# A change to a kernel

A Trainium2 kernel in Tile. Each change is traced through the code before it is run; then its result is given, and at the end why.

## The inputs

From the reference program:

~~~python
D_MODEL = 1024
BATCH = 1
SEQ = 256
DEPTH = 2
GRID_W = 64
CTX_LEN = 256
CHUNK = 64
N_MIXERS = 2
RET_HEADS = 4
RET_QK = D_MODEL
RET_V = 2 * D_MODEL
RET_DK = RET_QK // RET_HEADS
RET_DV = RET_V // RET_HEADS
RET_IN = 2 * RET_QK + 2 * RET_V
GLA_HEADS = 4
GLA_K = D_MODEL // 2
GLA_V = D_MODEL
GLA_DK = GLA_K // GLA_HEADS
GLA_DV = GLA_V // GLA_HEADS
GLA_GATE_RANK = 16
GLA_TAU = 16.0
GLA_IN = 2 * GLA_K + 2 * GLA_V + 2 * GLA_GATE_RANK
D_FF = ((8 * D_MODEL // 3 + 255) // 256) * 256
N_EXPERTS = 8
TOP_K = 2
D_FF_EXPERT = 7 * D_MODEL // 2
ROPE_BASE = 10000.0
EPS = 1e-6
N_RET = (DEPTH + 1) // 2
N_GLA = DEPTH // 2
kernel_name = 'hybrid_retention_gla_moe_prefix_dit'
_drawn_inputs = setup_inputs
def setup_inputs(seed: int = 0) -> dict:
    key = jax.random.key(seed)
    keys = iter(jax.random.split(key, 32))
    f32 = jnp.float32
    d = D_MODEL
    def nrm(shape, scale):
        return jax.random.normal(next(keys), shape, f32) * scale
    base_decay = jnp.log(-jnp.log1p(-(2.0 ** (-5.0 - jnp.arange(RET_HEADS, dtype=f32)))))
    return {
        'x': nrm((BATCH, SEQ, d), 1.0),
        'c': nrm((BATCH, d), 1.0),
        'ctx': nrm((BATCH, CTX_LEN, d), 1.0),
        'c_ctx': nrm((d,), 1.0),
        'ada_w': nrm((DEPTH, d, 6 * d), 0.5 * d ** -0.5),
        'ada_b': nrm((DEPTH, 6 * d), 0.02),
        'norm_mix_g': 1.0 + nrm((DEPTH, d), 0.02),
        'norm_ffn_g': 1.0 + nrm((DEPTH, d), 0.02),
        'final_g': 1.0 + nrm((d,), 0.02),
        'ret_w_in': nrm((N_RET, d, RET_IN), d ** -0.5),
        'ret_log_decay': base_decay[None, None, :] + nrm((N_RET, 2, RET_HEADS), 0.1),
        'ret_gn_w': 1.0 + nrm((N_RET, RET_V), 0.02),
        'ret_gn_b': nrm((N_RET, RET_V), 0.02),
        'ret_w_out': nrm((N_RET, RET_V, d), RET_V ** -0.5),
        'gla_w_in': nrm((N_GLA, d, GLA_IN), d ** -0.5),
        'gla_w_gate_up': nrm((N_GLA, 2, GLA_GATE_RANK, GLA_K), GLA_GATE_RANK ** -0.5),
        'gla_b_gate': nrm((N_GLA, 2, GLA_K), 0.1),
        'gla_norm_g': 1.0 + nrm((N_GLA, GLA_V), 0.02),
        'gla_w_out': nrm((N_GLA, GLA_V, d), GLA_V ** -0.5),
        'ffn_w_gate': nrm((N_RET, d, D_FF), d ** -0.5),
        'ffn_w_up': nrm((N_RET, d, D_FF), d ** -0.5),
        'ffn_w_down': nrm((N_RET, D_FF, d), D_FF ** -0.5),
        'moe_w_router': nrm((N_GLA, d, N_EXPERTS), d ** -0.5),
        'moe_w_gate': nrm((N_GLA, N_EXPERTS, d, D_FF_EXPERT), d ** -0.5),
        'moe_w_up': nrm((N_GLA, N_EXPERTS, d, D_FF_EXPERT), d ** -0.5),
        'moe_w_down': nrm((N_GLA, N_EXPERTS, D_FF_EXPERT, d), D_FF_EXPERT ** -0.5),
    }
def setup_inputs(seed=0):
    import zlib
    import numpy as np
    out = dict(_drawn_inputs(seed))
    spreads = {}
    factors = {'norm_mix_g': 3.826,
     'norm_ffn_g': 4.301,
     'final_g': 3.003,
     'ret_gn_w': 8.0,
     'ret_gn_b': 8.0,
     'gla_b_gate': 5.438,
     'gla_norm_g': 8.0}
    for name, (base, spread) in spreads.items():
        noise = np.random.default_rng([zlib.crc32(name.encode()), seed]).standard_normal(out[name].shape)
        drawn = base * np.exp(spread * noise) if base else spread * noise
        out[name] = jnp.asarray(drawn.astype(out[name].dtype))
    for name, factor in factors.items():
        out[name] = (out[name] * factor).astype(out[name].dtype)
    return out
~~~

## The kernel

This version passes the check below. Parts that the changes do not touch are left out, as marked.

~~~python
from contextlib import ExitStack
from itertools import chain
import concourse.bass as bass
import concourse.tile as tile
from concourse import mybir
from concourse._compat import with_exitstack
F32 = mybir.dt.float32
F32R = mybir.dt.float32r
AF = mybir.ActivationFunctionType
OP = mybir.AluOpType
P = 128
D = 1024
KT = D // P
NTOK = 512
DFF = 2816
EPS = 1e-6
BUFS = {"raw": 3, "wlo": 3, "whi": 4}
STREAMS = ((0, slice(256, 512)), (1, slice(0, 256)))
@with_exitstack
def tile_hybrid(ctx: ExitStack, tc: tile.TileContext, a, out):
    nc = tc.nc
    cp = ctx.enter_context(tc.tile_pool(name="cp", bufs=1))
    wp = ctx.enter_context(tc.tile_pool(name="wp", bufs=3))
    state = {"pieces": 2}
    def held(ends=None):
        order = ExitStack()
        for ins in ends or state.get("hold", ()):
            order.enter_context(tc.issue_after(ins))
        return order
    def slot(kind, dt=F32R):
        n = state[kind] = state.get(kind, 0) + 1
        pool, more = state.get("more", {}).get(kind, (None, 0))
        where = next(state["plan"][kind], None) if "plan" in state else None
# ... lines 34 to 40 left out
    def wraw(src):
        k = src.shape[1]
        v = slot("raw", F32)[:, :k * src.shape[2]].rearrange("p (k n) -> p k n", k=k)
        nc.sync.dma_start(v, src)
        return v
    def wsplit(src):
        if state.get("ready"):
            return state["ready"].pop(0)
        raw = wraw(src)
        k, n = src.shape[1:]
        hi, lo = (slot(kind)[:, :k * n].rearrange("p (k n) -> p k n", k=k) for kind in ("whi", "wlo"))
        with held():
            step = k // state["pieces"]
            for ks in (slice(i, i + step) for i in range(0, k, step)):
                nc.scalar.copy(hi[:, ks], raw[:, ks])
                nc.vector.tensor_sub(lo[:, ks], raw[:, ks], hi[:, ks].bitcast(F32))
# ... lines 57 to 60 left out
        nc.tensor.matmul(ps, lh, rh, start=first, stop=False)
        nc.tensor.matmul(ps, lh, rl, start=False, stop=False)
        nc.tensor.matmul(ps, ll, rh, start=False, stop=last)
    tp = ctx.enter_context(tc.tile_pool(name="tp", bufs=3))
    pro = ExitStack()
    pr = pro.enter_context(tc.tile_pool(name="pr", bufs=1, reuse_waits="tile"))
    tokens = [pr.tile([P, 2, D], F32, name=n) for n in ("tok_ctx", "tok_lat")]
    base = cp.tile([P, 131], F32, name="base")
    junk = pr.tile([P, D], F32, name="junk")
# ... lines 70 to 84 left out
    nc.scalar.dma_start(ld, a["ret_log_decay"][0].unsqueeze(0).to_broadcast([P, 2, 4]))
# ... lines 86 to 90 left out
    nc.vector.memset(inv, 1.0 / D)
# ... lines 92 to 97 left out
    hl = ap.tile([P, KT, NTOK], F32R, tag="hl", name="hl")
    vecT = cp.tile([P, 128], F32, name="vecT")
    wrt = cp.tile([P, KT, 8], F32, name="wrt")
# ... lines 101 to 103 left out
    mods = [cp.tile([P, 48, 2], F32, name=f"mod{i}") for i in range(2)]
    def new_ps(name="ps", bufs=None, tag="ps"):
        return state["pp"].tile([P, 512], F32, tag=tag, name=name, bufs=bufs or state["banks"])
    def gain(layer, which, base_col, A=None, ks=slice(0, KT)):
        A = A or cp.tile([P, KT, 2], F32, name=f"A{layer}{which}")
        n = ks.stop - ks.start
        g = vecT[:, base_col + ks.start:base_col + ks.stop].unsqueeze(2).to_broadcast([P, n, 2])
        sc = mods[layer][:, which * 24 + 8 + ks.start:which * 24 + 8 + ks.stop, :]
        nc.vector.scalar_tensor_tensor(A[:, ks, :], sc, 1.0, g, OP.add, OP.mult)
        return A
    def ada_raw(layer, c, hf):
        return wraw(rows(a["ada_w"][layer], hf * 512, 512, c * 512, 512))
    def ada_cols(layer, c0, n):
        ada_flush()
        ps = new_ps("psada")
        raw = wraw(rows(a["ada_w"][layer], 0, D, c0, n))
        for k in range(KT):
            g = 32 * (k % 4)
            nc.tensor.matmul(ps[g:g + 32, :n], cT[:, k, :], raw[:, k, :], start=k < 4, stop=k >= 4)
        ada_end(layer, c0, n, ps)
    def ada_chunk(layer, c):
        ada_flush()
        ps = new_ps("psada")
        for hf in range(2):
            raw = (state.get("ada_raw") or [ada_raw(layer, c, hf)]).pop(0)
            for k in range(4):
                nc.tensor.matmul(ps[32 * k:32 * k + 32, :], cT[:, hf * 4 + k, :], raw[:, k, :],
                                 start=hf == 0, stop=hf == 1)
        ada_end(layer, c * 512, 512, ps)
    def ada_end(layer, c0, n, ps):
        parts = []
        for i in range(0, n, 256):
            parts.append(tp.tile([P, 256], F32, tag="acc", name="part", bufs=2))
            nc.scalar.copy(parts[-1], ps[:, i:i + 256])
        def finish():
# ... lines 139 to 142 left out
            b = adabT[:, layer * 48 + r:layer * 48 + r + k].unsqueeze(2).to_broadcast([P, k, 2])
            nc.vector.tensor_tensor(mods[layer][:, r:r + k, :],
                                    ps2[:, 0:2 * k].rearrange("p (m s) -> p m s", s=2), b, OP.add)
        state["ada"] = finish
    def ada_flush():
        if state.get("ada"):
            state.pop("ada")()
    class Norm:
        def __init__(self, layer, which, A, stream):
            self.layer, self.which, self.A, (self.s, self.sl) = layer, which, A, stream
# ... lines 153 to 182 left out
        def spread(self):
# ... lines 184 to 186 left out
            nc.scalar.copy(self.r, ps)
        def apply(self, *kts):
            s, sl = self.s, self.sl
            A = self.A() if callable(self.A) else self.A
            for kt in kts:
                tmp = tp.tile([P, 256], F32, tag="half", name="tmp")
                B = mods[self.layer][:, self.which * 24 + kt, s:s + 1]
                nc.vector.scalar_tensor_tensor(tmp, xs[s][:, kt, :], A[:, kt, s:s + 1], self.r, OP.mult, OP.mult)
                nc.scalar.activation(hh[:, kt, sl], tmp, AF.Identity, bias=B)
                nc.vector.scalar_tensor_tensor(hl[:, kt, sl], tmp, B, hh[:, kt, sl].bitcast(F32), OP.add, OP.subtract)
# ... lines 197 to 202 left out
    class Boundary:
        def __init__(self, layer, which, base_col, order):
            A = []
            def get():
                if not A:
                    A.append(gain(layer, which, base_col))
                return A[0]
            self.order = order
            self.first, self.second = (Norm(layer, which, get, st) for st in order)
# ... lines 212 to 232 left out
    def add_gated(mt, ps, layer, which, streams, off=0):
        for s, sl in streams:
            g = mods[layer][:, which * 24 + 16 + mt, s:s + 1]
            nc.vector.scalar_tensor_tensor(xs[s][:, mt, :], ps[:, sl.start - off:sl.stop - off], g, xs[s][:, mt, :],
                                           OP.mult, OP.add)
    with ExitStack() as ph:
        p0 = ExitStack()
        state["pp"] = p0.enter_context(tc.tile_pool(name="pp", bufs=8, space=bass.MemoryType.PSUM))
        state["banks"] = 8
        ps = new_ps("psv")
# ... lines 243 to 246 left out
        for st, t in zip(STREAMS[::-1], tokens):
# ... lines 248 to 251 left out
            norms[-1].root(ss, 1.0 / D)
        for kt in range(KT):
# ... lines 254 to 257 left out
            nc.scalar.copy(xs[1][:, kt, :], ps[:, 0:256])
            nc.vector.tensor_copy(xs[0][:, kt, :], ps[:, 256:512])
        lat, cx = STREAMS
        def vectors():
            ps = new_ps("psv2")
            nc.tensor.transpose(ps[:, 128:224], adab, ident[:96, :96])
            nc.scalar.copy(adabT, ps[:, 128:224])
            nc.tensor.transpose(ps[:, 0:128], vec, ident)
            nc.scalar.copy(vecT, ps[:, 0:128])
        A = cp.tile([P, KT, 2], F32, name="A00")
        for n in norms:
            n.A = A
        def modulate(q):
            ada_flush()
            gain(0, 0, 16, A, slice(2 * q, 2 * q + 2))
# ... lines 273 to 282 left out
        retention(tc, nc, a, locals(), new_ps, wsplit, wraw, rows, mm3, add_gated, ada_chunk)
# ... lines 284 to 301 left out
def retention(tc, nc, a, env, new_ps, wsplit, wraw, rows, mm3, add_gated, ada_chunk):
    hh, hl, vecT, ident, cp, tp, epsc = (env[k] for k in ("hh", "hl", "vecT", "ident", "cp", "tp", "epsc"))
    w_in = a["ret_w_in"][0]
    w_out = a["ret_w_out"][0]
    with ExitStack() as ph:
# ... lines 307 to 329 left out
        def split(src, hi, lo):
            nc.scalar.copy(hi, src)
            nc.vector.tensor_sub(lo, src, hi.bitcast(F32))
        def pair(shape, tag):
            return [rp.tile([P] + shape, F32R, tag=tag + n, name=tag + n) for n in "hl"]
        def qk_proj(h):
            res = []
            for which, c0 in (("q", h * 256), ("k", 3072 + h * 256)):
                wh, wl = wsplit(rows(w_in, 0, D, c0, 256))
                th, tl = pair([2, NTOK], which)
                for dt in range(2):
                    ps = new_ps()
                    ms = slice(dt * 128, dt * 128 + 128)
                    for kt in range(KT):
                        mm3(ps, wh[:, kt, ms], wl[:, kt, ms], hh[:, kt, :], hl[:, kt, :], kt == 0, kt == KT - 1)
                    split(ps[:, 0:256], th[:, dt, 0:256], tl[:, dt, 0:256])
# ... lines 346 to 349 left out
                    cos, sin = (x.to_broadcast([P, 4, 64]) for x in (cos, sin))
                    nc.scalar.copy(sw[0:64], src[64:128])
                    nc.scalar.copy(sw[64:128], src[0:64])
# ... lines 353 to 355 left out
                    split(t, *(x[:, dt, 256:512].rearrange("p (r c) -> p r c", r=4) for x in (th, tl)))
                res.append((th, tl))
            return res
        def scores(q, k, dm, cm):
            pc, pl = pair([2, NTOK], "pc"), pair([2, 256], "pl")
# ... lines 361 to 374 left out
        def v_steps(h, v, n=2):
            pss = [new_ps() for _ in range(4)]
            step = KT // n
            for kt in range(KT):
# ... lines 379 to 381 left out
                for tt in range(4):
                    ts = slice(tt * 128, tt * 128 + 128)
                    mm3(pss[tt], hh[:, kt, ts], hl[:, kt, ts], wh[:, k, :], wl[:, k, :], kt == 0, kt == KT - 1)
# ... lines 385 to 387 left out
        def new_v():
            return pair([4, 512], "v")
# ... lines 390 to 420 left out
        def g_proj(h):
            g = [rp.tile([P, NTOK], F32, tag="g", name="g", bufs=4) for _ in range(4)]
            for hf in range(2):
                wh, wl = wsplit(rows(w_in, 0, D, 1024 + h * 512 + hf * 256, 256))
                for m in range(2):
                    ps = new_ps()
                    ms = slice(m * 128, m * 128 + 128)
                    for kt in range(KT):
                        mm3(ps, wh[:, kt, ms], wl[:, kt, ms], hh[:, kt, :], hl[:, kt, :], kt == 0, kt == KT - 1)
                    nc.scalar.activation(g[hf * 2 + m], ps, AF.Silu)
            return g
        def gated(h, o, g):
            oh, ol = [], []
            for ft in range(4):
# ... lines 435 to 446 left out
                nc.scalar.copy(oh[ft], u)
                nc.vector.tensor_sub(ol[ft], *(x.rearrange("p (t n) -> p t n", t=4) for x in (u, oh[ft].bitcast(F32))))
            return oh, ol
        def out_proj(h, oh, ol):
            ws = [wsplit(rows(w_out, h * 512 + hf * 256, 256, 0, D)) for hf in range(2)]
# ... lines 452 to 484 left out
        ada_chunk(0, 4)
        for h in range(4):
            if h < 3:
                g = g_proj(h)
                o = pv(pc, pl, v)
                ada_chunk(0, (5, 9, 7)[h])
# ... lines 491 to 494 left out
                ada_chunk(0, (8, 6, 10)[h])
# ... lines 496 to 498 left out
            else:
                o = pv(pc, pl, v)
                g = g_proj(h)
                ada_chunk(0, 11)
# ... lines 503 to 505 left out
def ffn(tc, nc, a, env, new_ps, wsplit, rows, mm3, add_gated):
    ada_chunk = env["ada_chunk"]
    hh, hl, tp = (env[k] for k in ("hh", "hl", "tp"))
    wg, wu, wd = (a["ffn_w_" + n][0] for n in ("gate", "up", "down"))
    with ExitStack() as ph:
        fp = ph.enter_context(tc.tile_pool(name="fp", bufs=2, reuse_waits="tile"))
        nc.sync.dma_start(env["wrt"], a["moe_w_router"][0].rearrange("(k p) e -> p k e", p=P))
        def up(c):
            gh, gl = wsplit(rows(wg, 0, D, c * 256, 256))
            uh, ul = wsplit(rows(wu, 0, D, c * 256, 256))
# ... lines 516 to 518 left out
            for part, cols in enumerate([slice(0, 256), slice(256, 512)] if c == 0 else [slice(0, 512)]):
                for m in range(2):
                    ms = slice(m * 128, m * 128 + 128)
                    pg, pu = banks[m]
                    for n, (ps, wh, wl) in enumerate(((pg, gh, gl), (pu, uh, ul))):
                        for kt in range(KT):
                            mm3(ps[:, cols], wh[:, kt, ms], wl[:, kt, ms], hh[:, kt, cols], hl[:, kt, cols],
# ... lines 526 to 531 left out
                    nc.scalar.copy(ah[:, m, cols], t)
                    nc.vector.tensor_sub(al[:, m, cols], t, ah[:, m, cols].bitcast(F32))
            return ah, al
        def down(cs, acts):
            ws = [wsplit(rows(wd, c * 256, 256, 0, D)) for c in cs]
# ... lines 537 to 553 left out
        for c in range(n):
# ... lines 555 to 557 left out
            if c < 10:
                ada_chunk(1, c)
# ... lines 560 to 563 left out
def gla(tc, nc, a, env, new_ps, wsplit, rows, mm3, add_gated):
    hh, hl, tp, vecT, ident, epsc = (env[k] for k in ("hh", "hl", "tp", "vecT", "ident", "epsc"))
# ... lines 566 to 568 left out
    with ExitStack() as ph:
# ... lines 570 to 578 left out
        rr = env["ap"].tile([P, KT, 256], F32, tag="x1", name="rr")
        v0 = gp.tile([P, 4, 512], F32, name="v0")
        slot = env["slot"]("raw", F32)
# ... lines 582 to 586 left out
        for d in range(2):
            for g in (0, 32, 64):
                nc.gpsimd.dma_start(wup[g + 16 * d:g + 16 * d + 16, d, :], a["gla_w_gate_up"][0, d])
            nc.gpsimd.dma_start(wup[96:98, d, :], a["gla_b_gate"][0, d:d + 1, :].to_broadcast([2, 512]))
# ... lines 591 to 607 left out
        def k_proj(ws, dst, cols, after=None):
            for p, (wh, wl) in enumerate(ws):
                ps = new_ps()
                for m in range(2):
                    ms = slice(m * 128, m * 128 + 128)
                    for kt in range(KT):
                        mm3(ps[:, m * 256:m * 256 + 256], wh[:, kt, ms], wl[:, kt, ms], hh[:, kt, cols],
                            hl[:, kt, cols], kt == 0, kt == KT - 1)
# ... lines 616 to 618 left out
                nc.scalar.copy(dst[:, 2 * p:2 * p + 2, :].rearrange("p h t -> p (h t)"), ps)
        def q_proj(p):
            wh, wl = wsplit(rows(w_in, 0, D, p * 256, 256))
            ps = new_ps()
            for m in range(2):
                ms = slice(m * 128, m * 128 + 128)
                for kt in range(KT):
                    mm3(ps[:, m * 256:m * 256 + 256], wh[:, kt, ms], wl[:, kt, ms], hh[:, kt, lat], hl[:, kt, lat],
# ... lines 627 to 646 left out
        def scores(p, res):
# ... lines 648 to 659 left out
            for lv, s in enumerate((128, 64, 32, 16, 8, 4, 2, 1)):
# ... lines 661 to 666 left out
                bm = B[:, :, :, 0, s - 1:s].to_broadcast([P, 2, n, s])
                cm = C[:, :, :, 1, 0:1].to_broadcast([P, 2, n, s])
# ... lines 669 to 682 left out
                if s == 128:
                    nc.scalar.copy(po.rearrange("p h j t -> p (h j t)"), ps)
                else:
                    nc.vector.copy_predicated(pd.rearrange("p h j t -> p (h j) t"),
                                              masks[:, lv - 1, :].unsqueeze(1).to_broadcast([P, 4, 128]),
# ... lines 688 to 693 left out
            for h in range(2):
# ... lines 695 to 700 left out
                nc.scalar.copy(pc[:, h, :, :].rearrange("p j t -> p (j t)"), ps)
            res.extend((pd, po, pc))
        def v_proj(p, res):
# ... lines 704 to 706 left out
            for hf in range(2):
                wh, wl = wsplit(rows(w_in, hf * 512, 512, 2048 + p * 512, 512))
                for k in range(4):
                    kt = hf * 4 + k
                    for tt in range(4):
                        ts = slice(tt * 128, tt * 128 + 128)
                        mm3(pss[tt], hh[:, kt, ts], hl[:, kt, ts], wh[:, k, :], wl[:, k, :], kt == 0, kt == KT - 1)
                    yield
            for tt in range(4):
                nc.scalar.copy(v[:, tt, :], pss[tt])
        def r_proj(p, res):
            r = rr[:, 4 * p:4 * p + 4, :]
            res.append(r)
            for hf in range(2):
                wh, wl = wsplit(rows(w_in, 0, D, 512 + p * 512 + hf * 256, 256))
                ps = new_ps()
                for m in range(2):
                    ms = slice(m * 128, m * 128 + 128)
                    for kt in range(KT):
                        mm3(ps[:, m * 256:m * 256 + 256], wh[:, kt, ms], wl[:, kt, ms], hh[:, kt, lat], hl[:, kt, lat],
                            kt == 0, kt == KT - 1)
                    yield
                nc.scalar.copy(r[:, 2 * hf:2 * hf + 2, :], ps.rearrange("p (m t) -> p m t", m=2))
        def pv(p, pd, po, pc, v):
            os = [t[:, 2 * p:2 * p + 2, :] for t in (q, kl)]
            ss = gc.tile([P, 4], F32, tag="ss", name="ss", bufs=2)
            for it in range(2):
# ... lines 734 to 741 left out
                for h in range(2):
                    nc.scalar.copy(os[it][:, h, :], ps[:, h * 256:h * 256 + 256])
# ... lines 744 to 747 left out
        def normed(os, ss):
# ... lines 749 to 756 left out
            nc.vector.tensor_tensor(u, u, r, OP.mult)
            nc.vector.tensor_scalar(u, u, -0.5, 1.5, OP.mult, OP.add)
            nc.vector.tensor_tensor(r, r, u, OP.mult)
            for it in range(2):
                nc.vector.tensor_tensor(os[it], os[it], r[:, 2 * it:2 * it + 2].unsqueeze(2).to_broadcast([P, 2, 256]), OP.mult)
            return os
        def gated(p, o, r):
            with tc.issue_after(last[0]):
                nc.scalar.activation(r, r, AF.Silu)
            oh, ol = (hh[:, 4 * p:4 * p + 4, i:i + 256] for i in (0, 256))
            for h in range(2):
                ps = new_ps()
                u = tp.tile([P, NTOK], F32, tag="sq", bufs=2, name="u")
                for m in range(2):
                    for it in range(2):
                        nc.tensor.transpose(ps[:, m * 256 + it * 128:m * 256 + it * 128 + 128],
                                            o[it][:, h, m * 128:m * 128 + 128], ident)
                    ft = 2 * h + m
                    i = 80 + 4 * p + ft
                    nc.vector.scalar_tensor_tensor(u[:, m * 256:m * 256 + 256], ps[:, m * 256:m * 256 + 256],
                                                   vecT[:, i:i + 1], r[:, ft, :], OP.mult, OP.mult)
                uv = u.rearrange("p (m t) -> p m t", m=2)
                nc.scalar.copy(oh[:, 2 * h:2 * h + 2, :], uv)
                nc.vector.tensor_sub(ol[:, 2 * h:2 * h + 2, :], uv, oh[:, 2 * h:2 * h + 2, :].bitcast(F32))
            return oh, ol
        def out_proj(p, oh, ol, then=None):
            ws = [wsplit(rows(w_out, p * 512 + hf * 256, 256, 0, D)) for hf in range(2)]
            if then:
                then(-1)
            for mt in range(KT):
                ps = new_ps()
                ms = slice(mt * 128, mt * 128 + 128)
                for ft in range(4):
                    wh, wl = ws[ft // 2]
                    mm3(ps[:, :256], wh[:, ft % 2, ms], wl[:, ft % 2, ms], oh[:, ft, :], ol[:, ft, :], ft == 0, ft == 3)
                add_gated(mt, ps, 1, 0, STREAMS[:1], off=256)
                if then:
                    then(mt)
                yield
        wk = [wsplit(rows(w_in, 0, D, 1536 + p * 256, 256)) for p in range(2)]
        run(k_proj(wk, kl, lat, env["edge2"].after))
        wa = env["wraw"](rows(w_in, 0, D, 3072, 32))
        wh = env["slot"]("whi")
        wh, wl = (wh[:, i:i + 768].rearrange("p (k c n) -> p k c n", k=KT, c=3) for i in (0, 768))
        wa = wa.unsqueeze(2).to_broadcast([P, KT, 3, 32])
        nc.scalar.copy(wh, wa)
        nc.vector.tensor_sub(wl, wa, wh.bitcast(F32))
        wh, wl = (t.rearrange("p k c n -> p k (c n)") for t in (wh, wl))
        wuh = gp.tile([98, 2, 512], F32R, name="wuh")
        aT = gp.tile([98, NTOK], F32R, name="aT")
        state = env["state"]
        state["hold"] = env["edge2"].second.ends
        with env["held"]():
            nc.scalar.copy(wuh, wup)
            nc.vector.scalar_tensor_tensor(wuh[64:98], wuh[64:98].bitcast(F32), env["base"][64:98, 130:131], wup[64:98],
                                           OP.mult, OP.add)
            for i in range(2):
                nc.scalar.copy(aT[96:98, i * 256:i * 256 + 256], one[96:98, :])
        def a_proj(cols):
            ps = new_ps()[0:96, 0:256]
            for kt in range(KT):
                mm3(ps, wh[:, kt, :], wl[:, kt, :], hh[:, kt, cols], hl[:, kt, cols], kt == 0, kt == KT - 1)
            nc.scalar.copy(aT[0:96, cols], ps)
            nc.vector.tensor_sub(aT[32:64, cols], ps[32:64, :], aT[32:64, cols].bitcast(F32))
        a_proj(lat)
        gates(lat, (257, 257))
        cumulate()
        run(q_proj(0))
        state.pop("hold")
        run(k_proj(wk, kc, slice(0, 256)))
        a_proj(slice(0, 256))
        gc = ph.enter_context(tc.tile_pool(name="gc", bufs=1, reuse_waits="tile"))
        v, r, s0, s1 = [], [], [], []
        def context_gates():
            gates(slice(0, 256), (0, 1))
            yield
        weave(chain(q_proj(1), context_gates(), v_proj(0, v), r_proj(0, r)), scores(0, s0), 15, 11)
        level = scores(1, s1)
        next(level)
        o = pv(0, *s0, v[0])
# ... lines 837 to 843 stand in the diff
    return tail
def moe(tc, nc, a, out, env, new_ps, wsplit, rows, mm3):
    hh, ap, tp, ident, mods = (env[k] for k in ("hh", "ap", "tp", "ident", "mods"))
    xT = env["xs"][0]
    wrt = env["wrt"]
    E, FE, FC = 8, 3584, 512
    NC = FE // FC
    lat = slice(256, 512)
    wg, wu, wd = (a["moe_w_" + n][0] for n in ("gate", "up", "down"))
    def sel(w, e):
        return w[e] if isinstance(e, int) else w[bass.ds(e, 1), :, :].rearrange("e k n -> (e k) n")
    with ExitStack() as ph:
        mp = ph.enter_context(tc.tile_pool(name="mp", bufs=1, reuse_waits="tile"))
# ... lines 857 to 869 stand in the diff
        w3 = mp.tile([P, 4, 2], F32, name="w3")
        def rstd(parts):
            m, t, r, u = (w3[:, i, :] for i in range(4))
            if len(parts) > 1:
                nc.vector.tensor_tensor(m, *parts, OP.add)
            nc.vector.tensor_scalar(m, m if len(parts) > 1 else parts[0], 1.0 / D, EPS, OP.mult, OP.add)
            nc.scalar.activation(t, m, AF.Sqrt)
            nc.vector.reciprocal(r, t)
            nc.vector.tensor_tensor(u, m, r, OP.mult)
            nc.vector.tensor_tensor(u, u, r, OP.mult)
            nc.vector.tensor_scalar(u, u, -0.5, 1.5, OP.mult, OP.add)
            nc.vector.tensor_tensor(r, r, u, OP.mult)
            return r
        def spread_row(col, dst):
            ps = new_ps()
            for k in range(4):
                nc.tensor.matmul(ps[:, k * 128:k * 128 + 128], col(k).to_broadcast([P, P]), ident, start=True, stop=True)
            nc.scalar.copy(dst, ps if len(dst.shape) == 2 else ps.rearrange("p (a n) -> p a n", a=dst.shape[1]))
        us = [new_ps() for _ in range(2)]
        ss = mp.tile([P, 2, 2], F32, name="ss")
        def route(kt):
            for tt in range(2):
                nc.tensor.matmul(us[tt][:, 0:E], xT[:, kt, tt * 128:tt * 128 + 128], aw[:, kt, :],
                                 start=kt == 0, stop=kt == KT - 1)
        def turn_tokens(q):
            for tt in range(2):
                ps = new_ps()
                for k in range(4):
                    nc.tensor.transpose(ps[:, k * 128:k * 128 + 128],
                                        xT[:, q * 4 + k, tt * 128:tt * 128 + 128], ident)
                junk = tp.tile([P, NTOK], F32, tag="sq", bufs=2, name="junk")
# ... lines 901 to 928 stand in the diff
        r = rstd([ss[:, 0, :], ss[:, 1, :]])
# ... lines 930 to 937 stand in the diff
                t = tp.tile([P, NTOK], F32, tag="sq", bufs=2, name="t")
                tv, xv, hv, lv = (v.rearrange("p (a n) -> p a n", a=2)
                                  for v in (t, xl[:, tt, qs], th[:, tt, qs], tl[:, tt, qs]))
                nc.vector.scalar_tensor_tensor(tv, xv, r[:, tt:tt + 1], A_b[q].rearrange("p (a n) -> p a n", a=2), OP.mult, OP.mult)
                nc.vector.tensor_tensor(tv, tv, B_b[q].rearrange("p (a n) -> p a n", a=2), OP.add)
                i = nc.scalar.copy(hv, tv)
                state["hold"] = [i.ins, nc.vector.tensor_sub(lv, tv, hv.bitcast(F32)).ins]
        gt = mp.tile([P, 2, E, E], F32, name="gt")
        eq = mp.tile([P, 2, E, E], F32, name="eq")
        selm = mp.tile([P, 2, E], F32, name="selm")
        gate = mp.tile([P, 2, E], F32, name="gate")
        mx = mp.tile([P, 2], F32, name="mx")
        other = lg.unsqueeze(2).to_broadcast([P, 2, E, E])
        mine = lg.unsqueeze(3).to_broadcast([P, 2, E, E])
        nc.vector.tensor_tensor(gt, other, mine, OP.is_gt)
        nc.vector.tensor_tensor(eq, other, mine, OP.is_equal)
        nc.vector.tensor_tensor(eq, eq, tri.unsqueeze(1).to_broadcast([P, 2, E, E]), OP.mult)
        nc.vector.tensor_tensor(gt, gt, eq, OP.add)
        nc.vector.tensor_reduce(selm, gt, mybir.AxisListType.X, OP.add)
        nc.vector.tensor_scalar(selm, selm, 1.5, None, OP.is_lt)
        pos = mp.tile([P, 2, E], F32, name="pos")
        ps = new_ps()
        nc.tensor.matmul(ps[:, 0:8], upper, selm[:, 0, :], start=True, stop=True)
        nc.tensor.matmul(ps[:, 8:16], one, selm[:, 0, :], start=True, stop=False)
        nc.tensor.matmul(ps[:, 8:16], upper, selm[:, 1, :], start=False, stop=True)
        pv = pos.rearrange("p t e -> p (t e)")
        nc.vector.scalar_tensor_tensor(pv, ps[:, 0:16], 1.0, selm.rearrange("p t e -> p (t e)"), OP.add, OP.mult)
        nc.vector.tensor_scalar(pv, pv, -1.0, None, OP.add)
        hidden(0)
        cmax = mp.tile([1, 1], F32, name="cmax")
        cint = mp.tile([1, 1], mybir.dt.int32, name="cint")
        def late():
            env["ada_flush"]()
            ps = new_ps()
            nc.tensor.matmul(ps[:, 0:8], one, selm[:, 0, :], start=True, stop=False)
            nc.tensor.matmul(ps[:, 0:8], one, selm[:, 1, :], start=False, stop=True)
            nc.vector.tensor_reduce(cmax, ps[0:1, 0:8], mybir.AxisListType.X, OP.max)
            nc.vector.tensor_copy(cint, cmax)
            nc.vector.tensor_reduce(mx, lg, mybir.AxisListType.X, OP.max)
            nc.vector.tensor_tensor(gate, lg, mx.unsqueeze(2).to_broadcast([P, 2, E]), OP.subtract)
            nc.scalar.activation(gate, gate, AF.Exp)
            nc.vector.tensor_tensor(gate, gate, selm, OP.mult)
            nc.vector.tensor_reduce(mx, gate, mybir.AxisListType.X, OP.add)
            nc.vector.reciprocal(mx, mx)
            nc.vector.tensor_tensor(gate, gate, mx.unsqueeze(2).to_broadcast([P, 2, E]), OP.mult)
            for hf in range(2):
                spread_row(lambda k: mods[1][:, 40 + 4 * hf + k, 0:1], g2b[:, hf * 512:hf * 512 + 512])
        env["p0"].close()
        env["state"]["pp"] = ph.enter_context(tc.tile_pool(name="pm", bufs=8, space=bass.MemoryType.PSUM, reuse_waits="tile"))
        env["state"]["banks"] = 6
        xs = [hh]
        GG = ap.tile([P, KT, 256], F32R, tag="x0", name="GG")
        def gather(p_col, g_col, n, eng=nc.scalar.copy):
            w = n * 128
            odd = state["pair"] = 1 - state.get("pair", 1)
            if not odd and len(xs) < 2:
                xs.append(ap.tile([P, KT, NTOK], F32R, tag="hl", name="xb"))
            G = GG[:, 4 * odd:4 * odd + 2, 0:w].rearrange("p t (e s) -> p t e s", e=n)
            GT = GG[:, 4 * odd + 2:4 * odd + 2 + n, :].rearrange("p e (t s) -> p e t s", t=2)
            gs = xp.tile([P, n], F32, tag="gs", name="gs")
            xh, xw = (xs[1 - odd][:, :, i:i + w].rearrange("p k (e s) -> p k e s", e=n) for i in (0, 256))
            def onehot():
                for tt in range(2):
                    for e in range(n):
                        nc.vector.tensor_scalar(G[:, tt, e, :], iota, p_col(tt, e), None, OP.is_equal)
            def turned():
                ps = new_ps()
                for e in range(n):
                    for tt in range(2):
                        nc.tensor.matmul(ps[:, e:e + 1], G[:, tt, e, :].bitcast(F32), g_col(tt, e),
                                         start=tt == 0, stop=tt == 1)
                nc.vector.tensor_copy(gs, ps[:, 0:n])
                ps = new_ps()
                for e in range(n):
                    for tt in range(2):
                        c = (e * 2 + tt) * 128
                        nc.tensor.transpose(ps[:, c:c + 128], G[:, tt, e, :].bitcast(F32), ident)
                nc.scalar.copy(GT, ps[:, 0:n * 256].rearrange("p (e t s) -> p e t s", e=n, t=2))
            def piece(kt):
                ps = new_ps()
                ks = slice(kt * 128, kt * 128 + 128)
                for o, src in ((0, th), (w, tl)):
                    for tt in range(2):
                        nc.tensor.matmul(ps[:, o:o + w], src[:, tt, ks], G[:, tt].rearrange("p e s -> p (e s)"),
                                         start=tt == 0, stop=tt == 1)
                nc.scalar.copy(xh[:, kt].rearrange("p e s -> p (e s)"), ps[:, 0:w])
                eng(xw[:, kt].rearrange("p e s -> p (e s)"), ps[:, w:2 * w])
            pieces = [onehot] + [lambda kt=kt: piece(kt) for kt in range(KT)] + [turned]
            return pieces, [(xh[:, :, e, :], xw[:, :, e, :], gs[:, e:e + 1], GT[:, e]) for e in range(n)]
        def part(w, k, n):
            return w[:, k, n * 512:n * 512 + 512]
        def up(e, c, xh, xw, mid=()):
            pss = []
            for w in (wg, wu):
                ps = new_ps()
                for hf in range(2):
                    wh, wl = wsplit(rows(sel(w, e), hf * 512, 512, c * FC, FC))
                    for k in range(4):
                        kt = hf * 4 + k
                        mm3(ps, xh[:, kt, :], xw[:, kt, :], wh[:, k, :], part(wl, k, 0), kt == 0, kt == KT - 1)
                    if mid and w is wg and hf == 0:
                        mid[0]()
                pss.append(ps)
                t = tp.tile([P, NTOK], F32, tag="sq", bufs=2, name="t") if w is wg else t
                if w is wg:
                    nc.scalar.activation(t, ps, AF.Silu)
                else:
                    nc.vector.tensor_tensor(t, t, ps, OP.mult)
            return t
        def turn(t):
            ps = new_ps()
            for k in range(4):
                nc.tensor.transpose(ps[:, k * 128:k * 128 + 128], t[:, k * 128:k * 128 + 128], ident)
            ah = xp.tile([P, 4, P], F32R, tag="ah", name="ah")
            al = xp.tile([P, 4, P], F32R, tag="al", name="al")
            pv = ps.rearrange("p (k s) -> p k s", k=4)
            nc.scalar.copy(ah, pv)
            nc.vector.tensor_sub(al, pv, ah.bitcast(F32))
            return ah, al
        def down(e, c, ah, al, y):
            for hf in range(2):
                wh, wl = wsplit(rows(sel(wd, e), c * FC + hf * 256, 256, 0, D))
                for k in range(2):
                    ft = hf * 2 + k
                    for nh in range(2):
                        ns = slice(nh * 512, nh * 512 + 512)
                        mm3(y[nh], ah[:, ft, :], al[:, ft, :], wh[:, k, ns], part(wl, k, nh),
                            c == 0 and ft == 0, c == NC - 1 and ft == 3)
        def scale(y, gs):
            yh, yl = (yy[:, 4 * i:4 * i + 4, :] for i in range(2))
            for nh in range(2):
                ns, rs = slice(nh * 512, nh * 512 + 512), slice(2 * nh, 2 * nh + 2)
                t = tp.tile([P, NTOK], F32, tag="sq", bufs=2, name="t")
                nc.vector.scalar_tensor_tensor(t, y[nh], gs, g2b[:, ns], OP.mult, OP.mult)
                t = t.rearrange("p (a n) -> p a n", a=2)
                nc.scalar.copy(yh[:, rs, :], t)
                nc.vector.tensor_sub(yl[:, rs, :], t, yh[:, rs, :].bitcast(F32))
            return yh, yl
        def scatter(GT, ys, tt, nh):
# ... lines 1077 to 1080 left out
            nc.vector.tensor_tensor(xl[:, tt, ns], xl[:, tt, ns], ps, OP.add)
# ... lines 1082 to 1088 left out
        def gathered(e):
            pieces, res = gather(lambda tt, i: pos[:, tt, e + i:e + i + 1], lambda tt, i: gate[:, tt, e + i:e + i + 1], 2,
                                 nc.scalar.copy)
# ... lines 1092 to 1098 left out
        yy = ap.tile([P, KT, 256], F32R, tag="x1", name="yy")
# ... lines 1100 to 1103 left out
        items = [(e, c) for e in range(E) for c in range(NC)]
        prev, y = None, None
        for e, c in items:
# ... lines 1107 to 1109 left out
            if e % 2 == 1 and c == 1 and e + 1 < E:
                todo += gathered(e + 1)
            if prev is None:
                t = up(e, c, ex[e][0], ex[e][1], [rest])
                state.pop("hold")
# ... lines 1115 to 1126 left out
        down(E - 1, NC - 1, *turn(prev[2]), y)
        for p in todo + scattered(E - 1, y):
            p()
        env["state"].pop("more")
        many = nc.values_load(cint[0:1, 0:1], min_val=0, max_val=256)
        with tc.If(many > 128):
            nc.vector.tensor_scalar(pos, pos, -128.0, None, OP.add)
            with tc.For_i(0, E, 1) as e:
# ... lines 1135 to 1144 left out
                for t in (pos, gate):
                    r = mp.tile([P, 2, E], F32, tag="rot", name="rot")
                    nc.vector.tensor_copy(r[:, :, 0:E - 1], t[:, :, 1:E])
                    nc.vector.tensor_copy(r[:, :, E - 1:E], t[:, :, 0:1])
                    nc.vector.tensor_copy(t, r)
        slot = env["slot"]
        fg = slot("raw", F32)[:, :D]
        nc.scalar.dma_start(fg, a["final_g"].unsqueeze(0).to_broadcast([P, D]))
        for tt in range(2):
            sq = slot("raw", F32)[:, :D]
            nc.scalar.activation(sq, xl[:, tt, :], AF.Square, accum_out=ss[:, 0, tt:tt + 1])
        r = rstd([ss[:, 0, :]])
        for tt in range(2):
            o = slot("raw", F32)[:, :D]
            nc.vector.scalar_tensor_tensor(o, xl[:, tt, :], r[:, tt:tt + 1], fg, OP.mult, OP.mult)
# ... lines 1160 to 1179 left out
    for at, t in ((0, np.arange(4)), (4, np.arange(64))):
# ... lines 1181 to 1214 left out
~~~

## The check

Each version is built for the chip and then run in the instruction-level simulator with its race detector on. The run must end, and the outputs must be finite and agree with the reference within bounds. A version can fail by a data race, a semaphore race, a deadlock, NaN or inf, wrong values, a read of memory that it has not written, or a refusal by the build. The simulator fills memory that was never written with NaN and refuses most reads of bytes that still belong to an earlier tile. Tile gives a tile its slot at its first write; tiles of one tag take their slots in the order in which the code first writes them, while other ready work may be reordered; a deadlock over slots is found when the kernel is built.

## Change 1, to the kernel above

~~~diff
--- before.py
+++ after.py
@@ -837,7 +837,12 @@
         weave(chain(v_proj(1, v), r_proj(1, r)), level, 12, 8)
         g = [gated(0, normed(*o), r[0])]
         o = pv(1, *s1, v[1])
+        spare = env["ap"].tile([P, 2, 2048], F32, tag="hl", name="spare")
+        state["spare"] = [lambda i=i: spare[:, i, :] for i in range(2)]
+        state["plan"] = {"raw": iter(state["spare"]), "wlo": iter([]), "whi": iter([])}
+        state["ada_raw"] = [env["ada_raw"](1, 10, hf) for hf in range(2)]
         run(out_proj(0, *g[0]))
+        env["ada_chunk"](1, 10)
         g.append(gated(1, normed(*o), r[1]))
     def tail(then):
         run(out_proj(1, *g[1], then=then))
@@ -857,13 +862,13 @@
         xp = ph.enter_context(tc.tile_pool(name="xp", bufs=2))
         env["state"]["more"] = {"raw": (mp, 3), "wlo": (mp, 0), "whi": (mp, 0)}
         km = mp.tile([P, 320], F32, name="km")
+        xl = mp.tile([P, 2, D], F32, name="xl")
+        g2b = mp.tile([P, D], F32, name="g2b")
+        state = env["state"]
         nc.gpsimd.dma_start(km, a["k_moe"])
         upper, iota, tri = km[:, 0:128], km[:, 128:256], km[:, 256:320].rearrange("p (e f) -> p e f", e=E)
         one = mp.tile([P, P], F32, name="one")
         nc.vector.memset(one, 1.0)
-        xl = mp.tile([P, 2, D], F32, name="xl")
-        th = mp.tile([P, 2, D], F32R, name="th")
-        tl = mp.tile([P, 2, D], F32R, name="tl")
         A = env["gain"](1, 1, 40, mp.tile([P, KT, 2], F32, name="A11"))
         aw = mp.tile([P, KT, E], F32, name="aw")
         nc.vector.tensor_tensor(aw, wrt, A[:, :, 0:1].to_broadcast([P, KT, E]), OP.mult)
@@ -901,28 +906,29 @@
                 nc.scalar.activation(junk, ps, AF.Square, accum_out=ss[:, q, tt:tt + 1])
                 nc.vector.tensor_copy(xl[:, tt, q * 512:q * 512 + 512], ps)
         state = env["state"]
-        g2b = mp.tile([P, D], F32, name="g2b")
         A_b = [g2b[:, 512 * q:512 * q + 512] for q in range(2)]
         B_b = [xp.tile([P, 512], F32, tag="ah", name="ab") for _ in range(2)]
         cb = mp.tile([P, E], F32, name="cb")
         def then(mt):
             if mt < 0:
-                spare = ap.tile([P, 2, 2048], F32, tag="hl", name="spare")
-                state["plan"] = {"raw": iter(["a", "a", lambda: spare[:, 0, :], lambda: spare[:, 1, :], lambda: ap.tile([P, 2048], F32, tag="x1", name="xr"), "b", "b", "b"]), "wlo": iter([]), "whi": iter([])}
+                spare = state["spare"]
+                state["plan"]["raw"] = iter(["b", "b", "a", "a", "a", "a", "a", lambda: ap.tile([P, 2048], F32, tag="x1", name="xr"), "b", *spare, "b", "b"])
+                state["ada_raw"] = [env["ada_raw"](1, 11, hf) for hf in range(2)]
+                env["ada_chunk"](1, 11)
                 state["ready"] = [wsplit(rows(sel(wg, 0), hf * 512, 512, 0, FC)) for hf in range(2)]
-                state["ada_raw"] = [env["ada_raw"](1, c, hf) for c in (10, 11) for hf in range(2)]
-                ps = new_ps()
-                for kt in range(KT):
-                    nc.tensor.matmul(ps[:, 0:E], mods[1][:, 24 + kt, 0:1].to_broadcast([P, P]), wrt[:, kt, :],
-                                     start=kt == 0, stop=kt == KT - 1)
-                nc.scalar.copy(cb, ps[:, 0:E])
-                for q in range(2):
-                    spread_row(lambda k: A[:, 4 * q + k, 0:1], A_b[q])
-                    spread_row(lambda k: mods[1][:, 24 + 4 * q + k, 0:1], B_b[q])
             if mt == 5:
                 turn_tokens(0)
+        def rows_of_h():
+            for q in range(2):
+                spread_row(lambda k: A[:, 4 * q + k, 0:1], A_b[q])
+                spread_row(lambda k: mods[1][:, 24 + 4 * q + k, 0:1], B_b[q])
         state["pieces"] = 1
         env["tail"](then)
+        ps = new_ps()
+        for kt in range(KT):
+            nc.tensor.matmul(ps[:, 0:E], mods[1][:, 24 + kt, 0:1].to_broadcast([P, P]), wrt[:, kt, :],
+                             start=kt == 0, stop=kt == KT - 1)
+        nc.scalar.copy(cb, ps[:, 0:E])
         turn_tokens(1)
         for kt in range(KT):
             route(kt)
@@ -930,8 +936,9 @@
         lg = mp.tile([P, 2, E], F32, name="lg")
         for tt in range(2):
             nc.vector.scalar_tensor_tensor(lg[:, tt, :], us[tt][:, 0:E], r[:, tt:tt + 1], cb, OP.mult, OP.add)
-        env["ada_chunk"](1, 10)
-        env["ada_chunk"](1, 11)
+        rows_of_h()
+        th = mp.tile([P, 2, D], F32R, name="th")
+        tl = mp.tile([P, 2, D], F32R, name="tl")
         def hidden(q):
             qs = slice(512 * q, 512 * q + 512)
             for tt in range(2):
~~~

### Trace

1. Hunks in order.
   - `gla`: a tile `spare` on `ap` tag `hl`, shape [P, 2, 2048] F32. `state["plan"]` is set with two spare entries, ada chunk 10 is loaded early, and `ada_chunk(1, 10)` runs after `out_proj(0)`.
   - `moe` head: `xl` and `g2b` move up, `th` and `tl` move down, and `state` is bound earlier.
   - `then(-1)`: the raw plan becomes 13 entries, with `*spare` at entries 10 and 11. Chunk 11 runs here.
   - `cb` moves after the tail. The row spreads move into `rows_of_h`, after `lg`. The two late `ada_chunk` calls go.

2. Names in `gla`. `state = env["state"]` stands before the new lines. `env["ap"]` was already in use there, and `env["ada_raw"]` and `env["ada_chunk"]` are locals of `tile_hybrid`. A chunk half is 4 x 512 = 2048 floats, which equals one `spare[:, i, :]`. All of `spare` is 4096 floats, the same as `hl` at KT x NTOK = 8 x 512, so the tag does not grow.

3. May `spare` take the place of `hl` at this point? The last readers of `hl` in `gla` are the projections in `weave(chain(v_proj(1, v), r_proj(1, r)), level, 12, 8)`, which stands above. `gated` stores only into `hh`, and `out_proj` reads those slices. The first DMA into `spare` therefore waits for matmuls that do not depend on it. That closes.

4. Chunk 10. `(state.get("ada_raw") or [...]).pop(0)` pops half 0, then half 1. The list is left empty, so a later call either finds a new list or loads afresh. `start=hf == 0` on four separate 32-partition quadrants is unchanged. The Trainium skill's PSUM page makes the clear apply per bank and quadrant, so the four groups do not clear each other.

5. Flushes. `gain(1, 1, 40, ...)` reads mods columns 32 to 39, which are chunks 8 and 9. `ada_chunk(1, 10)` flushes whatever is pending before `moe` begins. `rows_of_h` reads columns 24 to 31 and `A`, also from earlier chunks. `late()` calls `env["ada_flush"]()` before reading columns 40 to 47, which covers the pending chunk 11. Each read follows its write.

6. Moved rows. `cb` is written after the tail and read by the `lg` operation that follows `route`. `A_b` (inside `g2b`) and `B_b` are written by `rows_of_h()` before `hidden(0)`. `g2b` is rewritten in `late()`, and dependencies within that tile are tracked. `th` and `tl` are created before `hidden` is defined. No unwritten read appears here.

7. Raw entries by hand. In `tail`, `out_proj(1)` makes its two `wsplit` calls before `then(-1)`, while the old iterator is exhausted, so they get None. `then(-1)` then installs the new iterator. Entries 1 and 2 (`b`, `b`) go to chunk 11. Entries 3 and 4 (`a`, `a`) go to the two `ready` weights of expert 0. No further raw slot appears in the printed code until the expert loop.

8. First trips of the loop. `up(0, 0)` pops both ready pairs for `wg`. Its two `wu` calls take entries 5 and 6 (`a`, `a`). The next `up` would take entries 7 to 10: `a`, the `x1` tile, `b`, and `spare[:, 0]`. Entry 11, `spare[:, 1]`, follows. The exact interleaving with `down` lies in omitted lines, but either call takes raw slots in this sequence.

9. Does anything else want tag `hl` before entry 10? In `gather`, `odd = state["pair"] = 1 - state.get("pair", 1)` gives odd = 0 on the first call. Then `xs.append(ap.tile([P, KT, NTOK], F32R, tag="hl", name="xb"))` runs, and `xs[1 - odd]` is `xs[1]`, which is `xb`. So the first gather, for experts 0 and 1, writes its tokens into `xb`. `up(0, 0)` reads `ex[0][0]`, a view of `xb`, in its first matmul. Hence `xb` is first written, in code order, before the `wu` splits of trip 0 and well before entry 10.

10. What did the earlier plan do? Its entries were `a`, `a`, spare, spare, `x1`, `b`, `b`, `b`: two ready weights, four ada halves, two `wu`. Both spare uses ended in `ada_chunk(1, 10)`, before `hidden` and before `xb`. The new plan extends the life of `spare` past the first write of `xb`.

11. Can `xb` have its slot regardless? The bufs value of `ap` is in omitted lines. Its tags `x0`, `x1` and `hl` are each handed from a dead tile to the next (`hl`, `spare`, `xb`; `rr`, `xr`, `yy`), which fits one slot per tag. With one slot, `xb` waits for the release of `spare`, and a release depends on every access of that tile, including entries 10 and 11 and the split reads of them.

12. Can entries 10 and 11 finish without `xb`? Their readers are `nc.scalar.copy(hi[:, ks], raw[:, ks])` and the subtraction into `lo`. Those need `whi` and `wlo` slots, of which `BUFS` has 4 and 3, and `"more"` adds 0 to each. The ready pairs take two of each. The first `wu` half takes the third `wlo`. The second `wu` half already needs a `wlo` released by a `wg` matmul of `up(0, 0)`, which reads `xb`. The splits of entries 10 and 11 come several slots later still. The cycle is: `xb` write, release of `spare`, split of entry 10, free `wlo`, matmul of `up(0, 0)`, `xb` write.

13. Could reordering break the cycle? Tiles of one tag are first written in code order, so the split of entry 10 cannot overtake earlier `wlo` users. Hidden extra splits before the gather would not help if their pairs stayed unconsumed, since three `wlo` slots cannot hold that many.

14. Other place: `xr` on `x1` is entry 8, in about trip 1, while `yy` is first written by `scale` only after expert 0's last chunk. `rr` is last read in `gated(1, ...)`, before the tail. That tag stays in order.

15. Weighing: the moved rows, chunk 10 and the flushes close. The cycle over tag `hl` holds on every schedule if `ap` keeps one slot per tag, and it would be met while the slots are assigned, before any value is computed. The forecast is a deadlock found at build.

Verdict before the run: it deadlocks (chance of passing: 9 in 100).

### Result

The version deadlocked.

~~~text
DeadlockException: Deadlock detected!
Tile raw2_8940 (needed by I-8941, InstDMACopy from kernel.py::44) is waiting for a slot of tag 'raw2' (without tag= or offset=, a tile's tag is its name) of pool 'mp' (bufs=3); all of that tag's slots are held by raw2_8809, raw2_8894, raw2_8913.
Tile xb_8622 (needed by I-8633, InstTensorCopy from kernel.py::1030) is waiting for a slot of tag 'hl' of pool 'ap' (bufs=1); all of that tag's slots are held by spare_8131.
Tile whi_8763 (needed by I-8765, InstTensorCopy from kernel.py::55) is waiting for a slot of tag 'whi' (without tag= or offset=, a tile's tag is its name) of pool 'wp' (bufs=4); all of that tag's slots are held by whi_8370, whi_8376, whi_8725, whi_8743.
Tile wlo_8744 (needed by I-8746, InstTensorTensor from kernel.py::56) is waiting for a slot of tag 'wlo' (without tag= or offset=, a tile's tag is its name) of pool 'wp' (bufs=3); all of that tag's slots are held by wlo_8371, wlo_8377, wlo_8726.
Tile raw_8979 (needed by I-8980, InstDMACopy from kernel.py::44) is waiting for a slot of tag 'raw' (without tag= or offset=, a tile's tag is its name) of pool 'wp' (bufs=3); all of that tag's slots are held by raw_8741, raw_8761, raw_8961.
If the tiles on a line above must be live at the same time, raise bufs= for their tag or give some of them another tag.
  line 1218, in kernel: with tile.TileContext(nc) as tc:
~~~

## Trying a fix

Steps 9 to 12 found this fault: xb_8622 waits for tag 'hl' of 'ap' (bufs=1), held by spare_8131, while whi_8763 and wlo_8744 wait behind pairs unconsumed by `up(0, 0)`. All uses of `spare` must precede the first write of `xb`; the `ready` loads are such a place.

~~~diff
--- before.py
+++ after.py
@@ -913,5 +913,5 @@
             if mt < 0:
                 spare = state["spare"]
-                state["plan"]["raw"] = iter(["b", "b", "a", "a", "a", "a", "a", lambda: ap.tile([P, 2048], F32, tag="x1", name="xr"), "b", *spare, "b", "b"])
+                state["plan"]["raw"] = iter(["b", "b", *spare, "a", "a", "a", lambda: ap.tile([P, 2048], F32, tag="x1", name="xr"), "b", "a", "a", "b", "b"])
                 state["ada_raw"] = [env["ada_raw"](1, 11, hf) for hf in range(2)]
                 env["ada_chunk"](1, 11)
~~~

The two `ready` splits read `spare` without needing `xb`, so its release no longer depends on a matmul of `up(0, 0)`. The plan keeps 13 entries and the same number of each kind, with `xr` still entry 8. The new loads must wait for chunk 10's matmuls on the same bytes, which come earlier. What remains is the unseen rotation of `raw` after the plan and any value fault that the deadlock hid; both look small. Chance of passing: 85 in 100.

The patched version passed the check.

The pass confirms that the cycle over tag `hl` is gone and that the check finds no second fault behind it; the patched version was not run on a chip. The patch cures the fault. It gives up `spare` as a load buffer in the expert loop, where entries 10 and 11 are now `"a"`; the rest of the change stays. The forecast's remark on the rotation of `raw` rests on left-out lines.

## Why change 1 failed

The rule is Tile's: a tile's slot is released only after every access of that tile, and the check adds that tiles of one tag are first written in code order. With one slot, a later tile of the tag cannot start while an earlier one has a use still to come. Before the change both halves of `spare` fed chunk 10, whose matmuls come before `xb`.

On a chip. The build stops while the instructions are being ordered, so no program exists and nothing reaches a chip.

The trace in hindsight. Steps 9 and 12 decided it, and the cause is the real one.

Step 3 is false in "`gated` stores only into `hh`": it also writes `r` by `nc.scalar.activation(r, r, AF.Silu)` and `u`. Neither is on tag `hl`, so the conclusion stands.

Step 11 rested on an omitted line for the slots of `ap`; the message settles it. Step 8 left the order of `up` and `down` open, and step 9 took `ex[0][0]` for a view of `xb` although the lines that fill `ex` are left out. The message, in which `xb` waits for `spare` while the later splits wait for slots, agrees with both.

To carry over. When a plan moves a borrowed tile's last use later, find the next tile that takes its slot. Check whether that last use waits, through data or through other slots, on work that needs the next tile.
